# A change to a kernel

A Trainium2 kernel in raw Bass. Each change is traced through the code before it is run; then its result is given, and at the end why.

## The inputs

From the reference program:

~~~python
D_MODEL = 1024
BATCH = 1
SEQ = 256
DEPTH = 2
DEC_BATCH = 8
DEC_SEQ = 4
PAST_LEN = 2048
PAGE_SIZE = 128
N_MIXERS = 2
N_GLA_LAYERS = (DEPTH + 1) // 2
N_MLSTM_LAYERS = DEPTH // 2
N_DENSE_LAYERS = (DEPTH + 1) // 2
N_MOE_LAYERS = DEPTH // 2
QK_W = D_MODEL // 2
V_W = D_MODEL
GLA_HEADS = 4
GLA_DK = QK_W // GLA_HEADS
GLA_DV = V_W // GLA_HEADS
GLA_RANK = 16
GLA_TAU = 16.0
GLA_IN = 2 * QK_W + 2 * V_W + GLA_RANK
MLSTM_HEADS = 8
MLSTM_DK = QK_W // MLSTM_HEADS
MLSTM_DV = V_W // MLSTM_HEADS
GATE_CAP = 15.0
FORGET_BIAS = 3.0
MLSTM_IN = 2 * QK_W + 2 * V_W + 2 * MLSTM_HEADS
CHUNK = 64
D_FF = 2816
N_EXPERTS = 8
TOP_K = 2
D_FF_EXPERT = 3584
EPS = 1e-6
F32 = jnp.float32
kernel_name = 'gla_mlstm_hybrid_moe_decode_step'
~~~

The reference program's inputs, by name, type and shape:

~~~text
x_prompt: float32 [1, 256, 1024]
x_sample: float32 [8, 4, 1024]
state_gla_S: float32 [1, 8, 4, 128, 256]
state_mlstm_C: float32 [1, 8, 8, 64, 128]
state_mlstm_n: float32 [1, 8, 8, 64]
state_mlstm_m: float32 [1, 8, 8]
norm_mix: float32 [2, 1024]
norm_ffn: float32 [2, 1024]
norm_final: float32 [1024]
gla_w_in: float32 [1, 1024, 3088]
gla_w_a2: float32 [1, 16, 512]
gla_b_a: float32 [1, 512]
gla_g_norm: float32 [1, 4, 256]
gla_w_out: float32 [1, 1024, 1024]
mlstm_w_in: float32 [1, 1024, 3088]
mlstm_b_gate: float32 [1, 16]
mlstm_g_norm: float32 [1, 8, 128]
mlstm_w_out: float32 [1, 1024, 1024]
ffn_w_gu: float32 [1, 1024, 5632]
ffn_w_down: float32 [1, 2816, 1024]
moe_w_router: float32 [1, 1024, 8]
moe_b_router: float32 [1, 8]
moe_w_gu: float32 [1, 8, 1024, 7168]
moe_w_down: float32 [1, 8, 3584, 1024]
~~~

## The kernel

This version passes the check below. Parts that the changes do not touch are left out, as marked.

~~~python
from contextlib import ExitStack
import concourse.bass as bass
from concourse import mybir
F32 = mybir.dt.float32
F32R = mybir.dt.float32r
I32 = mybir.dt.int32
U32 = mybir.dt.uint32
ALU = mybir.AluOpType
ACT = mybir.ActivationFunctionType
AX_X = mybir.AxisListType.X
P = 128
D = 1024
KT = D // P
NP_, NB, NS = 256, 8, 4
NSM = NB * NS
T = NP_ + NSM
L = 128
NC = NP_ // L
TT = 3
TS = [(0, P), (P, P), (NP_, NSM)]
# ... lines 21 to 29 left out
CAP = 96
MORE = 5
ITEMS = NE + MORE + 1
SLOT = 2048
COLS = SLOT // KT
# ... lines 35 to 52 left out
STACK = 3 * NSM
# ... lines 54 to 56 left out
def bank_plan():
# ... lines 58 to 126 left out
        for tt in range(2):
# ... lines 128 to 158 left out
            for h in range(MH):
                if h == 3:
                    use("L1r7", 7)
                use(f"L1nb{h}", (0, 5, 3)[h % 3])
            for m in range(8):
                use(f"L1w{m}", 3 + m % 5)
        if layer == 0:
            use("Fss", 3)
            for f in range(FFT):
                base = 0 if (f % 2 == 0) else 4
                use(f"Fg{f}", base)
                use(f"Fu{f}", base + 1)
            for m in range(8):
                use(f"Fw{m}", [2, 3, 6, 7][m % 4])
    use("Mlog", 2)
    for kt in range(KT):
        use(f"Mx{kt}", kt % 2)
    use("Mrank", 0)
    use("Mga0", 1)
    use("Mga1", 3)
# ... lines 179 to 185 stand in the diff
LOOP_TURNS = {0: 4, 1: 4, 2: 4, 3: 4, 4: 1, 5: 1, 6: STEPS, 7: 1}
ROWS = T + CAP
MANY = 4096
def trunk_kernel(nc, ins, outs):
    uses, static_turns = bank_plan()
    (y_p, y_s, S_p, C_p, n_p, m_p, S_s, C_s, n_s, m_s) = outs
    h_rows = nc.dram_tensor("h_rows", [ROWS, D], F32, kind="Internal").ap()
    x_rows = nc.dram_tensor("x_rows", [ROWS, D], F32, kind="Internal").ap()
    with ExitStack() as ctx:
        def sb(name, shape, dt=F32):
            return ctx.enter_context(nc.sbuf_tensor(name, shape, dt))
        def sem(name):
            return ctx.enter_context(nc.semaphore(name))
        with nc.sbuf_tensor("ring", [P, RING * SLOT], F32) as ring:
            pass
        ring_lo = sb("ring_lo", [P, RING * SLOT], F32R)
        xT = sb("xT", [P, KT, T])
        with nc.sbuf_tensor("hT_split", [P, KT * T], F32R) as hT_split:
            pass
        hT = sb("hT", [P, KT, T])
        rbc = sb("rbc", [P, 2, T])
        psum = [ctx.enter_context(nc.psum_tensor(f"bank{b}", [P, 512], F32)) for b in range(8)]
        ident = sb("ident", [P, P])
        ones = sb("ones", [P, P])
        before = sb("before", [P, P])
# ... lines 211 to 219 left out
        slot_no = sb("slot_no", [P, CAP])
# ... lines 221 to 266 left out
        tab_pos = sb("tab_pos", [P, ITEMS * TT])
# ... lines 268 to 345 left out
        def es(name, shape, dt=F32):
            return expert_mem.enter_context(nc.sbuf_tensor(name, shape, dt))
        w_hi = es("w_hi", [P, SPLIT, SLOT], F32R)
        w_lo = es("w_lo", [P, SPLIT, SLOT], F32R)
        xg_hi = es("xg_hi", [P, KT, CAP], F32R)
        xg_lo = es("xg_lo", [P, KT, CAP], F32R)
        aT_hi = [es("aT_hi", [P, 4, CAP], F32R)[:, :, :]]
        aT_lo = [es("aT_lo", [P, 4, CAP], F32R)[:, :, :]]
        for n, a in enumerate((aT_hi, aT_lo)):
            at = 3 * WIDE + n * 4 * CAP
            a.append(hT_split[:, at:at + 4 * CAP].rearrange("p (f c) -> p f c", f=4))
        h_tok = es("h_tok", [P, TT, D])
        x_acc = es("x_acc", [P, TT, D])
        hT_flat = hT[0:CAP, :, :].rearrange("p k t -> p (k t)")
        sg = hT_flat[:, 0:2 * WIDE].rearrange("p (a n) -> p a n", a=2)
        act = hT_flat[:, 2 * WIDE:3 * WIDE]
        ye_hi = es("ye_hi", [CAP, D], F32R)
        ye_lo = es("ye_lo", [CAP, D], F32R)
        selT = es("selT", [CAP, TT * P], F32R)
        sel = es("sel", [P, TT, CAP])
        gate_token = es("gate_token", [P, TT, 2])
        slot_gate = es("slot_gate", [CAP, 1])
        gate_next = es("gate_next", [CAP, 1])
        pad_row = es("pad_row", [CAP, 1])
# ... lines 370 to 375 stand in the diff
        par_loaded = sem("par_loaded")
        small_loaded = sem("small_loaded")
        late_loaded = sem("late_loaded")
        x_loaded = sem("x_loaded")
        p_zero = sem("p_zero")
        qz_zero = sem("qz_zero")
        slot_loaded = [sem(f"slot_loaded{s}") for s in range(RING)]
        fhi_ready = sem("fhi_ready")
        flo_ready = sem("flo_ready")
        mlo_ready = sem("mlo_ready")
        qhi_first = sem("qhi_first")
        qlo_first = sem("qlo_first")
        hhi_ready = sem("hhi_ready")
        hlo_ready = sem("hlo_ready")
        ffa_ready = sem("ffa_ready")
        whi_ready = sem("whi_ready")
        wlo_ready = sem("wlo_ready")
        hi_ready = sem("hi_ready")
        split_used = sem("split_used")
        part_used = sem("part_used")
        bank_full = [sem(f"bank_full{b}") for b in range(8)]
        bank_free = [sem(f"bank_free{b}") for b in range(8)]
# ... lines 398 to 410 left out
        qg_ready = sem("qg_ready")
        kend_ready = sem("kend_ready")
        S_loaded = [sem(f"S_loaded{b}") for b in range(NB)]
        S_stored = sem("S_stored")
        S_last = sem("S_last")
        kb_ready = sem("kb_ready")
        kx_ready = sem("kx_ready")
        rowx_stacked = sem("rowx_stacked")
        v3hi_ready = sem("v3hi_ready")
        k3hi_ready = sem("k3hi_ready")
        k3_ready = sem("k3_ready")
        qm_ready = sem("qm_ready")
        own_done = sem("own_done")
        osq_ready = sem("osq_ready")
        mean_ready = sem("mean_ready")
        rowx_ready = sem("rowx_ready")
        f_ready = sem("f_ready")
        decay_parts_ready = sem("decay_parts_ready")
        weight_parts_ready = sem("weight_parts_ready")
        og_ready = sem("og_ready")
        thi_ready = sem("thi_ready")
# ... lines 432 to 437 stand in the diff
        outlo_ready = sem("outlo_ready")
        tanh_ready = sem("tanh_ready")
        fabs_ready = sem("fabs_ready")
        fln_ready = sem("fln_ready")
        mexpo_ready = sem("mexpo_ready")
        mexp_ready = sem("mexp_ready")
        q_half = sem("q_half")
        dmp_ready = sem("dmp_ready")
        dexp_ready = sem("dexp_ready")
        qw_ready = sem("qw_ready")
        norm_ready = sem("norm_ready")
        n_new_ready = sem("n_new_ready")
        prompt_S_stored = sem("prompt_S_stored")
        prompt_C_stored = sem("prompt_C_stored")
        small_stored = sem("small_stored")
        pad_zero = sem("pad_zero")
        tok_cleared = sem("tok_cleared")
        w_rt_scaled = sem("w_rt_scaled")
        g_loaded = sem("g_loaded")
        hg_ready = sem("hg_ready")
# ... lines 458 to 479 left out
        last_ready = sem("last_ready")
# ... lines 481 to 504 left out
        def full(name):
            b, k = uses[name]
            return bank_full[b], k + 1
        def copied(name):
            b, k = uses[name]
            return bank_free[b], k + 1
        def loop_full(b, k, i):
            return bank_full[b], i * LOOP_TURNS[b] + (static_turns[b] + k + 1)
        def loop_before(b, k, i):
            return bank_free[b], i * LOOP_TURNS[b] + (static_turns[b] + k)
# ... lines 515 to 539 left out
        QUARTER = SLOT // 4
# ... lines 541 to 565 left out
        def split_free(eng, j, i):
            if j == SPLIT - 1:
                eng.wait_ge(bank_full[YB[1]], i + static_turns[YB[1]])
# ... lines 569 to 571 left out
            else:
                kind, nth, x = expert_order[j - SPLIT]
                if kind != "d" and x == 1:
                    eng.wait_ge(*loop_full((GB if kind == "g" else UB)[nth % 2], nth // 2, i))
# ... lines 576 to 585 left out
        def turned_hi(ac, nth, i):
            ac.wait_ge(*loop_full(TB, nth, i))
            ac.activation(aT_hi[nth % 2], psum[TB][:, 0:4 * CAP].rearrange("p (f c) -> p f c", f=4), ACT.Copy).then_inc(hi_ready, 1)
        block = ctx.enter_context(nc.Block())
        @block.sync
        def _(sp):
            def small(dst, src, done=small_loaded):
                sp.dma_start(dst, src, allow_slow_non_contiguous=True).then_inc(done, 16)
            small(par_rows[0:16, :], ins["norm_mix"].rearrange("l (t p) -> (l t) p", p=P), par_loaded)
            small(par_rows[16:32, :], ins["norm_ffn"].rearrange("l (t p) -> (l t) p", p=P), par_loaded)
            small(par_rows[32:36, :], ins["gla_b_a"].rearrange("l (t p) -> (l t) p", p=P), par_loaded)
            small(par_rows[36:44, :], ins["gla_g_norm"].rearrange("l h (t p) -> (l h t) p", p=P), par_loaded)
            small(par_rows[44:52, :], ins["mlstm_g_norm"].rearrange("l h p -> (l h) p"), par_loaded)
            for i, (src, _) in enumerate(static_loads):
                dst, s = slot(i)
                if i == 3:
                    small(w_lr[:, :, :], ins["gla_w_in"][0, :, 3072:3088].rearrange("(t p) n -> p t n", p=P))
                    small(w_a2[:, :], ins["gla_w_a2"][0])
                    small(w_rt[:, :, :], ins["moe_w_router"][0].rearrange("(t p) n -> p t n", p=P))
                    small(b_rt[:, :], ins["moe_b_router"].broadcast_to([P, NE]))
                    small(g_final[:, :], ins["norm_final"].rearrange("(a n) -> a n", a=1).broadcast_to([P, D]))
                    small(b_i[:, :], ins["mlstm_b_gate"][0, 0:MH].rearrange("(h a) -> h a", a=1))
                    small(b_f[GATE_ROW:GATE_ROW + MH, :], ins["mlstm_b_gate"][0, MH:2 * MH].rearrange("(h a) -> h a", a=1))
                    small(m_chunk[:, 0, NC:NC + NB], ins["state_mlstm_m"][0].rearrange("b h -> h b"))
# ... lines 610 to 613 left out
                if 4 <= i < 8:
                    a, g = divmod(i - 4, 2)
                    small(w_gate[:, a, g, :, :], ins["mlstm_w_in"][0, a * 4 * P:(a + 1) * 4 * P, 3072 + g * MH:3072 + (g + 1) * MH]
                          .rearrange("(t p) n -> p t n", p=P), late_loaded)
                if 8 <= i < 16:
                    a, j = divmod(i - 8, 4)
                    small(n_sm[64 * a:64 * a + 64, j, :], ins["state_mlstm_n"][0].rearrange("b (j a) k -> a j k b", a=2)[a, j], late_loaded)
            w_gu, w_dn = ins["moe_w_gu"][0], ins["moe_w_down"][0]
            def load(e, j):
                kind, nth, x = expert_order[j]
                dst, s = expert_slot(j)
                if kind == "d":
                    r = nth * WIDE + x * 2 * P
                    src = w_dn[bass.ds(e, 1), r:r + 2 * P, :].rearrange("e (t p) n -> p (e t) n", p=P)
                else:
                    c = nth * WIDE + (FE if kind == "u" else 0)
                    src = w_gu[bass.ds(e, 1), x * HALF * P:(x + 1) * HALF * P, c:c + WIDE].rearrange("e (t p) n -> p (e t) n", p=P)
# ... lines 631 to 651 left out
            n_items = sp.value_load(tab_i[0:1, 15:16], min_val=NE, max_val=NE + MORE)
            with sp.Fori(NE - 1, n_items) as i:
                e = sp.value_load(tab_i[0:1, bass.ds(i, 1)], min_val=0, max_val=NE - 1)
                load_pass(i, e)
                following = sp.value_load(tab_i[0:1, bass.ds(i + 1, 1)], min_val=0, max_val=NE - 1)
                load_first(i, following)
            for n in range(2 * (TT - 1)):
                tt, half = divmod(n + 2, 2)
                t0, m = TS[tt]
                cols = slice(half * 512, (half + 1) * 512)
                dst = y_p[0, t0:t0 + m, cols] if tt < 2 else y_s.rearrange("b t d -> (b t) d")[:, cols]
                sp.wait_ge(out_ready, n + 1)
                sp.dma_start(dst, x_acc[0:m, tt, cols]).then_inc(out_stored, 16)
        @block.gpsimd
        def _(gp):
# ... lines 667 to 674 left out
            c(gp.memset(ident[:, :], 0.0))
            keep(ident[:, :], ALU.not_equal, [[-1, P]], 1, fill=1.0)
# ... lines 677 to 699 left out
            small = {"allow_small_or_imprecise_dtypes": True}
            c(gp.iota(slot_no[:, :], [[1, CAP]], int(BIG), 0, **small))
            c(gp.iota(expert_no[:, :], [[1, NE]], 0, 0, **small))
            c(gp.iota(cand_e[:, :, :], [[0, 2], [1, NE]], 0, 0, **small))
            c(gp.iota(cand_skip[:, :, :], [[CAP, 2], [0, NE]], CAP, 0, **small))
            c(gp.iota(more_no[:, :], [[1, MORE]], 1, 0, **small))
            c(gp.memset(tab_pos[:, :], 0.0))
# ... lines 707 to 812 left out
            gp.iota(gate_token[:, :, 1:2], [[P, TT], [0, 1]], -MANY, 1, **small).then_inc(tok_ready, 1)
            gp.iota(pad_row[:, :], [[0, 1]], T, 1, **small).then_inc(tok_ready, 1)
            gp.memset(turn_mark[:, :], 0.0).then_inc(marked, 1)
            gp.iota(row_now[:, :], [[0, 1]], T, 1).then_inc(tok_ready, 1)
            gp.wait_ge(tok_ready, 3)
            gp.wait_ge(scattered, 16)
            def token_rows(dram, sbuf, done, back=False):
                for tt, (t0, n) in enumerate(TS):
                    a, b = dram[t0:t0 + n, :], sbuf[0:n, tt, :]
# ... lines 822 to 832 left out
            pos3 = tab_pos[:, :].rearrange("p (i t) -> p t i", t=TT)
# ... lines 834 to 847 left out
                table_step(gp.tensor_tensor(picked[:, :, :, 0:n], picked[:, :, :, 0:n], picked[:, :, :, n:2 * n], ALU.add))
            def last_sum(out, v):
                return gp.tensor_tensor(out, picked[:, v, :, 0], picked[:, v, :, 1], ALU.add)
            last_sum(pos3[:, :, NE:NE + MORE], slice(1, 1 + TT))
            last_sum(gate3[:, :, NE:NE + MORE], slice(1 + TT, n_values))
            table_step(last_sum(tab_f[:, NE:NE + MORE], 0))
            gp.tensor_copy(tab_i[:, 0:15], tab_f[:, 0:15]).then_inc(table_ready, 1)
            gp.wait_ge(rows_zero, 16)
            gp.wait_ge(rows_stored, 96)
            n_items = gp.value_load(tab_i[0:1, 15:16], min_val=NE, max_val=NE + MORE)
            with gp.Fori(0, n_items) as i:
                gp.wait_ge(*loop_before(MB, 0, i))
                for b in YB:
                    gp.wait_ge(bank_free[b], i + (static_turns[b] + 1))
                gp.wait_ge(marked, i * 2 + 1)
                gp.tensor_tensor(turn_mark[:, :], pad_row[0:1, :], pad_row[0:1, :], ALU.add).then_inc(marked, 1)
                gp.indirect_dma_start(x_rows[:, :], bass.IndirectOffsetOnAxis(ap=row_now[:, :], axis=0), ye, None,
                                      compute_op=ALU.add).then_inc(scattered, 16)
                gp.wait_ge(*loop_before(MB, 1, i))
                gp.wait_ge(marked, i * 2 + 2)
# ... lines 868 to 873 stand in the diff
            token_rows(x_rows, x_acc, x_back, back=True)
        @block.tensor
        def _(pe):
            taken = [0]
            def begin(name):
                b, k = uses[name]
                if k:
                    pe.wait_ge(bank_free[b], k)
                return psum[b]
            def end(mm, name):
                mm.then_inc(bank_full[uses[name][0]], 1)
            pe.wait_ge(const_ready, N_FIRST)
            bk = begin("x0")
            for n in range(11):
                pe.matmul(bk[:, 0:P], ones[:, :], ident[:, :], start=True, stop=True)
            pe.wait_ge(par_loaded, 16 * 5)
            bk = begin("par")
            end(pe.transpose(bk[:, 0:52], par_rows[:, :], ident[0:52, 0:52]), "par")
            pe.wait_ge(x_loaded, 48)
            for kt in range(KT):
                bk = begin(f"x{kt}")
                for tt, (t0, n) in enumerate(TS):
                    mm = pe.transpose(bk[:, t0:t0 + n], xtok[0:n, tt, kt * P:(kt + 1) * P], ident[0:n, 0:n])
# ... lines 897 to 917 left out
            def three(out, w_hi_, w_lo_, x_hi, x_lo, first, last):
                pe.matmul(out, w_hi_, x_hi, start=first, stop=False, skip_group_check=True)
                pe.matmul(out, w_hi_, x_lo, start=False, stop=False, skip_group_check=True)
                return pe.matmul(out, w_lo_, x_hi, start=False, stop=last, skip_group_check=True)
# ... lines 922 to 929 left out
            def first_tile():
# ... lines 931 to 934 left out
                for kt in range(KT):
                    pe.wait_ge(qhi_first, kt // 2 + 1)
                    pe.wait_ge(hlo_ready, kt + 1)
                    pe.matmul(bk[:, 0:T], hi[:, kt, 0:P], mh_hi[:, kt, :], start=(kt == 0), stop=False, skip_group_check=True)
                    pe.matmul(bk[:, 0:T], hi[:, kt, 0:P], mh_lo[:, kt, :], start=False, stop=False, skip_group_check=True)
                sums = begin("L0ss")
                for q in range(4):
                    pe.wait_ge(qlo_first, q + 1)
                    for kt in (2 * q, 2 * q + 1):
                        mm = pe.matmul(bk[:, 0:T], lo[:, kt, 0:P], mh_hi[:, kt, :], start=False, stop=(kt == KT - 1), skip_group_check=True)
# ... lines 945 to 964 left out
            def value_tokens(l, s):
                for a in range(2):
                    pe.wait_ge(*copied(f"{l}vt{2 * s + a}"))
                for tt in range(TT):
                    t0, n = TS[tt][0], P if tt < 2 else STACK
                    name = f"{l}v{s}{tt}"
                    bk = begin(name)
                    for a in range(2):
                        mm = pe.transpose(bk[0:n, a * P:(a + 1) * P], vT[(2 * s + a) % 4][:, t0:t0 + n], ident[:, :])
# ... lines 974 to 1027 left out
            def token_tile(kt):
                pe.wait_ge(*copied(f"L1w{kt}"))
                bk = begin(f"Mx{kt}")
                for tt, (t0, n) in enumerate(TS):
                    mm = pe.transpose(bk[0:n, tt * P:(tt + 1) * P], xT[:, kt, t0:t0 + n], ident[:, :])
# ... lines 1033 to 1036 left out
                bk = psum[uses["Mlog"][0]]
                for tt, (t0, n) in enumerate(TS):
                    mm = pe.matmul(bk[0:n, tt * NE:(tt + 1) * NE], xT[:, kt, t0:t0 + n], w_rt[:, kt, :],
                                   start=(kt == 0 and tt == 0), stop=(kt == KT - 1), skip_group_check=True)
# ... lines 1041 to 1060 left out
            for tt, (t0, n) in enumerate(TS):
# ... lines 1062 to 1064 left out
                for h in range(GH):
                    if tt < 2:
                        mm = pe.transpose(bk[0:n, h * P:(h + 1) * P], kend[:, h, t0:t0 + n], ident[:, :])
                    else:
                        mm = pe.transpose(bk[0:STACK, h * P:(h + 1) * P], kx[:, h, :], ident[:, :])
# ... lines 1070 to 1072 left out
            for tt, (t0, n) in enumerate(TS):
# ... lines 1074 to 1076 left out
                for h in range(GH):
                    mm = pe.matmul(bk[0:n, h * n:(h + 1) * n], k0[:, h, t0:t0 + n], q0[:, h, t0:t0 + n], start=True, stop=True)
# ... lines 1079 to 1101 left out
            def update_sample1(p):
                pe.wait_ge(kb_ready, NB + p + 1)
                bk = begin(f"L1us{p}")
                for g in range(MH):
                    mm = pe.matmul(bk[:, g // 2 * MDV:(g // 2 + 1) * MDV], kb1[:, p % 2, g * P:(g + 1) * P],
                                   v3_all[:, g * MDV:(g + 1) * MDV], start=(g == 0), stop=(g == MH - 1), skip_group_check=True)
                end(mm, f"L1us{p}")
            def own_part(tt, n, scores, names, done=False):
                per = 8 // len(names)
                for half, name in enumerate(names):
                    bk = begin(name)
                    for m in range(per):
                        g = per * half + m
                        mm = pe.matmul(bk[:, m * n:(m + 1) * n], v_tok[0:n, tt, g * P:(g + 1) * P], scores(g),
                                       start=(m == 0), stop=done, skip_group_check=True)
# ... lines 1117 to 1119 left out
            def state_part(l, c, state, query):
                pe.wait_ge(*copied(f"{l}up{c - 1}a"))
                pe.wait_ge(*copied(f"{l}up{c - 1}b"))
                for half, x in enumerate("ab"):
                    name = f"{l}o{c}{x}"
                    bk = psum[uses[name][0]]
                    for m in range(4):
                        g = 4 * half + m
                        mm = pe.matmul(bk[:, m * L:(m + 1) * L], state(g), query(g), start=False, stop=True, skip_group_check=True)
# ... lines 1129 to 1148 left out
            for b in range(NB):
                pe.wait_ge(S_loaded[b], 16)
                for h in range(GH):
                    mm = pe.matmul(inter[h * NSM:(h + 1) * NSM, 0:GDV], qm0[:, b, h, :], Ss[b][:, h, :],
                                   start=(b == 0), stop=(b == NB - 1), skip_group_check=True)
# ... lines 1154 to 1159 left out
            by_half_head = psum[uses["L0o2"][0]][:, 0:8 * NSM].rearrange("p (h a t) -> p a h t", h=GH, a=2)
            for a in range(2):
                mm = pe.matmul(by_half_head[:, a], o_tok0[:, a * P:(a + 1) * P], ident[:, :],
                               start=False, stop=True, skip_group_check=True)
# ... lines 1164 to 1232 left out
            def row_tokens():
# ... lines 1234 to 1236 left out
                for tt, (t0, n) in enumerate(TS):
                    for a, r in enumerate((2, 7)):
                        c = (2 * tt + a) * MH
                        if tt < 2:
                            mm = pe.transpose(bk[0:n, c:c + MH], rows[:, r, t0:t0 + n], ident[0:MH, 0:MH])
                        else:
                            mm = pe.transpose(bk[0:STACK, c:c + MH], rowx[:, a, :], ident[0:MH, 0:MH])
# ... lines 1244 to 1248 left out
            def key_tokens(tt):
                t0, n = TS[tt]
# ... lines 1251 to 1254 left out
                for j in range(4):
                    if tt < 2:
                        mm = pe.transpose(bk[0:n, j * P:(j + 1) * P], k1[:, j, t0:t0 + n], ident[:, :])
                    else:
                        mm = pe.transpose(bk[0:STACK, j * P:(j + 1) * P], kx[:, j, :], ident[:, :])
                end(mm, f"L1kt{tt}")
            def decay(tt, part, g0, per):
                t0, n = TS[tt]
                bk = begin(f"L1db{tt}{part}")
                pe.wait_ge(decay_parts_ready, 1)
                for h in range(per):
                    mm = pe.matmul(bk[0:n, h * n:(h + 1) * n], head_row[:, g0 + h, 0:n], row_parts[:, t0:t0 + n], start=True, stop=True)
                end(mm, f"L1db{tt}{part}")
            def scores(tt, part, g0, per):
                t0, n = TS[tt]
                bk = begin(f"L1sc{tt}{part}")
                for g in range(g0, g0 + per):
                    mm = pe.matmul(bk[0:n, (g - g0) * n:(g - g0 + 1) * n], k1[:, g // 2, t0:t0 + n], qz[:, g, t0:t0 + n], start=True, stop=True)
                end(mm, f"L1sc{tt}{part}")
            def norm_steps(js):
                bk = psum[uses["L1nu"][0]]
# ... lines 1276 to 1311 left out
            den = psum[uses["L1den"][0]]
            def den_own(tt, t0, n, Pm):
                for g in range(MH):
                    pe.matmul(den[0:MH, t0:t0 + n], head_col[0:n, g, :], Pm[:, g, :], start=(tt == 0 and g == 0),
                              stop=False, skip_group_check=True)
            def inter1():
                pe.wait_ge(norm_ready, 1)
                for g in range(MH):
                    pe.matmul(den[0:MH, L:2 * L], n_cols[:, 1, g, :], qwz[:, g, L:2 * L],
                              start=False, stop=True, skip_group_check=True)
# ... lines 1322 to 1339 left out
            def own_samples():
# ... lines 1341 to 1344 left out
                for g in range(MH):
                    mm = pe.matmul(den[0:MH, NP_:T], head_col[:, g, :], qn[:, g, :], start=False, stop=True, skip_group_check=True)
# ... lines 1347 to 1349 left out
                end(pe.transpose(bk[0:4 * (NB + 1), 0:P], n_all[:, :, :].rearrange("p b j -> p (b j)"), ident[:, :]), "L1nt")
# ... lines 1351 to 1355 left out
            for b in range(NB):
                pe.wait_ge(S_loaded[b], 16 + 32)
                for j in range(4):
                    r = j % 2 * 2 * NSM
                    mm = pe.matmul(inter[r:r + 2 * NSM, j // 2 * MDV:(j // 2 + 1) * MDV], qm1[:, b, 2 * j:2 * j + 2, :], Cs[b][:, j, :],
                                   start=(b == 0 and j < 2), stop=(b == NB - 1), skip_group_check=True)
# ... lines 1362 to 1367 left out
            for a in range(2):
                mm = pe.matmul(psum[uses["L1o2"][0]][:, a * P:(a + 1) * P], o_tok1[:, a * P:(a + 1) * P],
                               ident[:, :], start=False, stop=True, skip_group_check=True)
# ... lines 1371 to 1396 left out
            pe.matmul(bk[:, 0:TT * NE], before[:, :], chosen[:, :, :], start=True, stop=False, skip_group_check=True)
            for s in range(TT):
                n = TT - s
                mm = pe.matmul(bk[:, (s + 1) * NE:(TT + 1) * NE].rearrange("p (a e) -> p a e", a=n), ones[:, :],
                               chosen[:, s, :].unsqueeze(1).broadcast_to([P, n, NE]), start=False, stop=(s == TT - 1),
                               skip_group_check=True)
            end(mm, "Mrank")
            for n in range(2):
                pe.matmul(psum[uses["Mga1"][0]][:, 0:T], ones[:, :], going[:, :], start=True, stop=True)
            def gather(bank_of):
                for half in range(2):
                    b = bank_of(half)
                    for m in range(4):
                        kt = 4 * half + m
                        for tt in range(TT):
                            mm = pe.matmul(psum[b][:, m * CAP:(m + 1) * CAP], h_tok[:, tt, kt * P:(kt + 1) * P], sel[:, tt, :],
                                           start=(tt == 0), stop=(tt == TT - 1))
                    mm.then_inc(bank_full[b], 1)
            def first_bank(half):
                begin(f"Mga{half}")
                return uses[f"Mga{half}"][0]
            pe.wait_ge(h_scaled, TT)
            pe.wait_ge(sel_ready, 1)
            gather(first_bank)
            def item_rows(out):
                for tt in range(TT):
                    mm = pe.matmul(out[0:CAP, 0:2], sel[:, tt, :], gate_token[:, tt, :], start=(tt == 0), stop=(tt == TT - 1))
                return mm
            pe.wait_ge(gates_ready, 1)
            end(item_rows(begin("Mgt")), "Mgt")
            pe.wait_ge(items_ready, 1)
            n_items = pe.value_load(tab_i[0:1, 15:16], min_val=NE, max_val=NE + MORE)
            def scatter(n, i):
                half, tt = divmod(n, TT)
                b, k = LAST[n]
# ... lines 1432 to 1439 stand in the diff
                    pe.wait_ge(bank_free[b], i + (static_turns[b] + 1))
            pe.wait_ge(pad_zero, 2)
            with pe.Fori(0, n_items) as i:
                def parts(kind, nth, x):
                    at = expert_at[kind, nth, x]
                    pe.wait_ge(wlo_ready, i * PER + (at + 1))
                    k = 2 if kind == "d" else HALF
                    return [w[:, at % SPLIT, :].rearrange("p (k n) -> p k n", k=k) for w in (w_hi, w_lo)]
                def project(kind, nth):
                    b = (GB if kind == "g" else UB)[nth % 2]
                    pe.wait_ge(*loop_before(b, nth // 2, i))
                    for x in range(2):
                        hi, lo = parts(kind, nth, x)
                        for m in range(HALF):
                            kt = x * HALF + m
                            mm = three(psum[b][0:CAP, :], xg_hi[:, kt, :], xg_lo[:, kt, :], hi[:, m, :], lo[:, m, :],
                                       kt == 0, kt == KT - 1)
                        mm.then_inc(*((split_used, 1) if x == 0 else (bank_full[b], 1)))
                def turn_act(nth):
                    pe.wait_ge(*loop_before(UB[nth % 2], nth // 2 + 1, i))
                    pe.wait_ge(*loop_before(TB, nth, i))
                    for f in range(4):
                        mm = pe.transpose(psum[TB][:, f * CAP:(f + 1) * CAP], act[:, f * P:(f + 1) * P], ident[0:CAP, 0:CAP])
                    mm.then_inc(bank_full[TB], 1)
                def down(nth, xs=(0, 1)):
                    pe.wait_ge(*loop_before(TB, nth + 1, i))
                    if nth == 0:
                        output_read(i)
                    for x in xs:
                        hi, lo = parts("d", nth, x)
                        for half in range(2):
                            c = slice(half * 512, (half + 1) * 512)
                            for m in range(2):
                                f = 2 * x + m
                                end_ = nth == STEPS - 1 and f == 3
                                mm = three(psum[YB[half]][0:CAP, :], aT_hi[nth % 2][:, f, :], aT_lo[nth % 2][:, f, :], hi[:, m, c], lo[:, m, c],
                                           nth == 0 and f == 0, end_)
                            if end_:
                                mm.then_inc(bank_full[YB[half]], 1)
                        if not end_:
                            mm.then_inc(split_used, 1)
                def next_tokens(i):
                    pe.wait_ge(gathered, i * 16 + 16)
                    for half in range(2):
                        b = GAB[half]
                        pe.wait_ge(*loop_before(b, 3, i))
                        for m in range(4):
                            kt = 4 * half + m
                            mm = pe.transpose(psum[b][:, m * CAP:(m + 1) * CAP], xg_tok[:, kt * P:(kt + 1) * P], ident[0:CAP, 0:CAP])
                        mm.then_inc(bank_full[b], 1)
                for b in GAB:
                    pe.wait_ge(*loop_before(b, 0, i))
                project("g", 0)
                project("u", 0)
                for nth in range(1, STEPS):
                    project("g", nth)
                    turn_act(nth - 1)
                    if nth == 3:
                        pe.wait_ge(sel_ready, i + 2)
                        pe.wait_ge(*loop_before(MB, 0, i))
                        item_rows(psum[MB]).then_inc(bank_full[MB], 1)
                    project("u", nth)
                    if nth < STEPS - 1:
                        down(nth - 1)
                next_tokens(i)
                down(STEPS - 2, (0,))
                turn_act(STEPS - 1)
# ... lines 1507 to 1517 stand in the diff
        def _(ac):
            chain = [0]
            def step(ins_):
                chain[0] += 1
                ins_.then_inc(a_chain, 1)
                ac.wait_ge(a_chain, chain[0])
            def take(name):
                b, k = uses[name]
                ac.wait_ge(bank_full[b], k + 1)
                return psum[b]
            def free(ins_, name):
                ins_.then_inc(bank_free[uses[name][0]], 1)
            one, zero = one_col[:, 0:1], one_col[:, 1:2]
            for tt in range(2):
                ac.dma_start(xtok[:, tt, :], ins["x_prompt"][0, tt * P:(tt + 1) * P, :]).then_inc(x_loaded, 16)
            ac.dma_start(xtok[0:NSM, 2, :], ins["x_sample"].rearrange("b t d -> (b t) d")).then_inc(x_loaded, 16)
            def square(kt):
                ac.activation(hT[:, kt, :], xT[:, kt, :], ACT.Square, bias=zero).then_inc(sq_ready, 1)
            def norm(i, name, source, readers, dst, late=1, between=(), inside={}):
                if readers:
# ... lines 1538 to 1596 left out
            def values(l, after):
                for s in range(D // COLS):
                    cols = slice(s * COLS, (s + 1) * COLS)
                    for tt in range(2):
                        name = f"{l}v{s}{tt}"
                        free(ac.activation(v_tok[:, tt, cols], take(name)[:, 0:COLS], ACT.Copy), name)
                    bk = take(f"{l}v{s}2")
                    ac.activation(v_tok[0:NSM, 2, cols], bk[0:NSM, 0:COLS], ACT.Copy)
                    ac.activation(v3[:, cols], bk[0:STACK, 0:COLS], ACT.Copy).then_inc(v3hi_ready, 1)
# ... lines 1606 to 1632 left out
            def first_quarter(q):
                raw, hi, _ = split_parts(0, 0)
                cols = slice(q * QUARTER, (q + 1) * QUARTER)
                ac.wait_ge(slot_loaded[0], 16)
                ac.activation(hi[:, cols], raw[:, cols], ACT.Copy).then_inc(qhi_first, 1)
# ... lines 1638 to 1644 left out
            for kt in range(KT):
# ... lines 1646 to 1649 left out
                ac.activation(hT[:, kt, :], xT[:, kt, :] if kt in (0, 3) else psum[kt][:, 0:T], ACT.Square, bias=zero).then_inc(sq_ready, 1)
# ... lines 1651 to 1744 left out
            def decay_exp(tt):
                n = TS[tt][1]
# ... lines 1747 to 1797 left out
            for kt in range(KT):
# ... lines 1799 to 1801 left out
                cols = slice(kt * P, (kt + 1) * P)
                ac.activation(x_acc[:, 0:2, cols], bk[:, 0:2 * P].rearrange("p (a b) -> p a b", a=2), ACT.Copy)
                free(ac.activation(x_acc[0:NSM, 2, cols], bk[0:NSM, 2 * P:3 * P], ACT.Copy), f"Mx{kt}")
                if kt in (KT - 3, KT - 1):
                    part, cols = (0, slice(0, (kt + 1) * P)) if kt < KT - 1 else (1, slice((KT - 2) * P, D))
                    ac.wait_ge(*copied(f"Mx{kt}"))
                    ac.wait_ge(*copied(f"Mx{kt - 1}"))
                    for tt, (t0, n) in enumerate(TS):
                        ac.activation(squares[0:n, tt, cols], x_acc[0:n, tt, cols], ACT.Square, bias=zero[0:n],
# ... lines 1811 to 1815 left out
            for tt, (t0, n) in enumerate(TS):
# ... lines 1817 to 1828 left out
            n_items = ac.value_load(tab_i[0:1, 15:16], min_val=NE, max_val=NE + MORE)
            def read_output(i, out):
                ac.wait_ge(scattered, i * 16 + 16)
                for half in range(2):
                    b = YB[half]
                    ac.wait_ge(bank_full[b], i + static_turns[b])
                    ac.wait_ge(*loop_before(b, 0, i))
                    yield b, ac.activation(out[:, half * 512:(half + 1) * 512], psum[b][0:CAP, :], ACT.Copy, scale=slot_gate[:, 0:1])
            def next_hi(i):
                for half in range(2):
                    ac.wait_ge(*loop_full(GAB[half], 3, i))
                    ac.activation(xg_hi[:, 4 * half:4 * half + 4, :],
                                  psum[GAB[half]][:, 0:4 * CAP].rearrange("p (k c) -> p k c", k=4), ACT.Copy).then_inc(hi_ready, 1)
            ac.wait_ge(pad_zero, 2)
            with ac.Fori(0, n_items) as i:
                for j in range(1, PER):
                    weight_hi(j, i)
                    due = expert_order[j - SPLIT] if j >= SPLIT else None
                    if j == SPLIT - 1:
                        for b, ins_ in read_output(i, ye):
                            ins_.then_inc(bank_free[b], 1)
# ... lines 1850 to 1852 left out
                    if due and due[0] == "g" and due[2] == 1:
                        t = due[1]
                        b = GB[t % 2]
                        ac.wait_ge(*loop_full(b, t // 2, i))
                        ac.wait_ge(*loop_before(UB[t % 2], t // 2, i))
                        ac.activation(sg[:, t % 2, :], psum[b][0:CAP, :], ACT.Silu, bias=zero[0:CAP]).then_inc(bank_free[b], 1)
# ... lines 1859 to 1861 left out
            for b, ins_ in read_output(n_items, ye_hi):
                ins_.then_inc(ye_hi_ready, 1)
            step(ac.activation(st[:, 5, :], par[:, 0:TT], ACT.Abs_reciprocal_sqrt, bias=zero))
            for i, (b, k) in enumerate(LAST):
                half, tt = divmod(i, TT)
                n, cols = TS[tt][1], slice(half * 512, (half + 1) * 512)
                ac.wait_ge(*loop_before(b, k + 1, n_items))
                ac.activation(h_tok[0:n, tt, cols], x_acc[0:n, tt, cols], ACT.Square, bias=zero[0:n], scale=D ** -0.5,
# ... lines 1870 to 1883 left out
        def _(ve):
            chain = [0]
            def step(ins_):
                chain[0] += 1
                ins_.then_inc(v_chain, 1)
                ve.wait_ge(v_chain, chain[0])
            def take(name):
                b, k = uses[name]
                ve.wait_ge(bank_full[b], k + 1)
                return psum[b]
            def free(ins_, name):
                ins_.then_inc(bank_free[uses[name][0]], 1)
# ... lines 1896 to 1945 left out
            def values_lo(l, n_before, s):
# ... lines 1947 to 1949 left out
                free(ve.tensor_tensor(v, psum[uses[name][0]][NSM:2 * NSM, 0:COLS], v.bitcast(F32), ALU.subtract), name)
# ... lines 1951 to 1990 left out
            for q in range(4):
                cols = slice(q * QUARTER, (q + 1) * QUARTER)
                ve.wait_ge(qhi_first, q + 1)
                ve.tensor_tensor(lo[:, cols], raw[:, cols], hi[:, cols].bitcast(F32), ALU.subtract).then_inc(qlo_first, 1)
            def turned_rows(kts):
                for kt in kts:
                    ve.wait_ge(sq_ready, kt + 1)
                    free(ve.tensor_copy(xT[:, kt, :], psum[kt][:, 0:T]), f"x{kt}")
# ... lines 1999 to 2078 left out
            for tt in range(TT):
                n = TS[tt][1]
# ... lines 2081 to 2128 left out
            ve.tensor_copy(m_chunk[:, 2, 0:1], rows[:, 2, 0:1]).then_inc(bank_free[uses["L0ns"][0]], 1)
# ... lines 2130 to 2211 left out
            def both(out, x, y, op):
                for t0, t1_, c0, n in ((0, NP_, 0, NC), (NP_, T, NC, NB)):
                    w = (t1_ - t0) // n
                    ins_ = ve.tensor_tensor(rows[:, out, t0:t1_].rearrange("p (c t) -> p c t", c=n),
                                            rows[:, x, t0:t1_].rearrange("p (c t) -> p c t", c=n),
# ... lines 2217 to 2269 left out
            def decay_rows(tt):
                n = TS[tt][1]
# ... lines 2272 to 2280 left out
            def decay_mask(tt):
                n = TS[tt][1]
# ... lines 2283 to 2285 left out
            def decay_scores(tt):
                n = TS[tt][1]
# ... lines 2288 to 2374 left out
            def clear_rows(h):
                if h == 5:
                    ve.memset(selT[:, :].bitcast(F32), 0.0).then_inc(pad_zero, 1)
# ... lines 2378 to 2392 left out
            def token_gain(kt):
                ve.wait_ge(*copied(f"Mx{kt}"))
                cols = slice(kt * P, (kt + 1) * P)
                ve.tensor_tensor(h_tok[:, 0:2, cols], x_acc[:, 0:2, cols], g_ffn[:, cols].unsqueeze(1).broadcast_to([P, 2, P]), ALU.mult)
                ve.tensor_tensor(h_tok[0:NSM, 2, cols], x_acc[0:NSM, 2, cols], g_ffn[0:NSM, cols], ALU.mult).then_inc(hg_ready, 1)
# ... lines 2398 to 2413 left out
            for tt, (t0, n) in enumerate(TS):
# ... lines 2415 to 2428 left out
            step(ve.tensor_tensor(oh1[:, :, :], e_no, spread(top_f[:, :, 0:1]), ALU.is_equal))
            step(ve.tensor_tensor(oh2[:, :, :], e_no, spread(top_f[:, :, 1:2]), ALU.is_equal))
# ... lines 2431 to 2433 left out
            pos3 = tab_pos[:, :].rearrange("p (i t) -> p t i", t=TT)
            stt(pos3[:, :, 0:NE], bk[:, 0:TT * NE].rearrange("p (t e) -> p t e", t=TT), BIG, chosen[:, :, :], ALU.add, ALU.mult)
            free_step(ve.tensor_copy(count[:, :], bk[:, TT * NE:(TT + 1) * NE]), "Mrank")
            def select(at, ready):
                for tt in range(TT):
                    ins_ = ve.tensor_scalar(sel[:, tt, :], slot_no[:, :], tab_pos[:, at(tt)], None, ALU.is_equal)
# ... lines 2440 to 2464 left out
            ve.tensor_tensor(pick[:, :, :], o16.unsqueeze(1).broadcast_to([P, MORE, 2 * NE]),
                             more_no[:, :].unsqueeze(2).broadcast_to([P, MORE, 2 * NE]), ALU.is_equal).then_inc(pick_ready, 1)
# ... lines 2467 to 2476 left out
            def next_rows(bk):
                ve.tensor_copy(gate_next[:, :], bk[0:CAP, 0:1])
# ... lines 2479 to 2481 left out
            n_items = ve.value_load(tab_i[0:1, 15:16], min_val=NE, max_val=NE + MORE)
            def add_piece(n, i):
                half, tt = divmod(n, TT)
                b, k = LAST[n]
                m = TS[tt][1]
                ve.wait_ge(*loop_full(b, k, i))
                o = x_acc[0:m, tt, half * 512:(half + 1) * 512]
                ve.tensor_tensor(o, o, psum[b][0:m, :], ALU.add).then_inc(bank_free[b], 1)
            def output_lo(half):
                b = YB[half]
                cols = slice(half * 512, (half + 1) * 512)
                ve.wait_ge(ye_hi_ready, half + 1)
                stt(ye_lo[:, cols], psum[b][0:CAP, :], slot_gate[:, 0:1], ye_hi[:, cols].bitcast(F32), ALU.mult, ALU.subtract)\
                    .then_inc(ye_lo_ready, 1)
            def turned_lo(nth, i):
                ve.wait_ge(hi_ready, i * HI_TURNS + (2 + nth + 1 + (2 if nth == STEPS - 1 else 0)))
                ve.tensor_tensor(aT_lo[nth % 2], psum[TB][:, 0:4 * CAP].rearrange("p (f c) -> p f c", f=4),
                                 aT_hi[nth % 2].bitcast(F32), ALU.subtract).then_inc(bank_free[TB], 1)
            with ve.Fori(0, n_items) as i:
                for j in range(1, PER):
                    due = expert_order[j - SPLIT] if j >= SPLIT else None
                    if due and due[0] == "u" and due[2] == 1:
                        t = due[1]
                        b = UB[t % 2]
                        ve.wait_ge(*loop_before(GB[t % 2], t // 2 + 1, i))
                        ve.wait_ge(*loop_full(b, t // 2, i))
                        ve.tensor_tensor(act[:, :], sg[:, t % 2, :], psum[b][0:CAP, :], ALU.mult).then_inc(bank_free[b], 1)
                    weight_lo(j, i)
                    if due and due[0] == "g" and due[2] == 1 and due[1]:
                        turned_lo(due[1] - 1, i)
                    if due == ("g", 1, 0):
                        ve.wait_ge(table_ready, 1)
                        ve.tensor_copy(gate_token[:, :, 0:1], tab_gate[:, bass.ds(i * TT + TT, TT)].unsqueeze(2))
                        select(lambda tt: bass.ds(i * TT + (TT + tt), 1), sel_ready)
                    if due == ("g", 4, 0):
                        ve.wait_ge(*loop_full(MB, 0, i))
                        ve.wait_ge(scattered, i * 16 + 32)
                        ve.tensor_copy(slot_gate[:, :], gate_next[:, :])
                        ve.tensor_copy(row_now[:, :], row_next[:, :]).then_inc(row_taken, 1)
                        ve.wait_ge(row_taken, i + 1)
                        next_rows(psum[MB]).then_inc(bank_free[MB], 1)
                    if due == ("u", STEPS - 1, 1):
                        turned_lo(STEPS - 1, i)
                        for half in range(2):
# ... lines 2526 to 2537 stand in the diff
                add_piece(n, n_items)
            ve.wait_ge(fsq_ready, TT + 1)
            ve.tensor_tensor(x_acc[:, 0, :], x_acc[:, 0, :], g_final[:, :], ALU.mult).then_inc(g_applied, 1)
            ve.wait_ge(fsq_ready, 2 * TT)
            stt(st[:, 4, :], st[:, 0, :], EPS, st[:, 1, :], ALU.add, ALU.add).then_inc(fmean_ready, 1)
            ve.wait_ge(fmean_ready, 1)
            ve.wait_ge(finv_ready, 1)
            polish(st[:, 4, :], st[:, 5, :], st[:, 3, :], lambda ins_: ins_.then_inc(fr_ready, 1))
            ve.wait_ge(fr_ready, 1)
            for tt in range(1, TT):
                for half in range(2):
                    n, cols = TS[tt][1], slice(half * 512, (half + 1) * 512)
                    stt(x_acc[0:n, tt, cols], x_acc[0:n, tt, cols], st[0:n, 5, tt:tt + 1], g_final[0:n, cols], ALU.mult, ALU.mult)\
                        .then_inc(out_ready, 1)
_INS = ["x_prompt", "x_sample", "state_gla_S", "state_mlstm_C", "state_mlstm_n", "state_mlstm_m",
        "norm_mix", "norm_ffn", "norm_final", "gla_w_in", "gla_w_a2", "gla_b_a", "gla_g_norm", "gla_w_out",
        "mlstm_w_in", "mlstm_b_gate", "mlstm_g_norm", "mlstm_w_out", "ffn_w_gu", "ffn_w_down",
        "moe_w_router", "moe_b_router", "moe_w_gu", "moe_w_down"]
_OUTS = [(1, NP_, D), (NB, NS, D), (1, 1, GH, P, GDV), (1, 1, MH, 64, MDV), (1, 1, MH, 64), (1, 1, MH),
         (1, NB, GH, P, GDV), (1, NB, MH, 64, MDV), (1, NB, MH, 64), (1, NB, MH)]
# ... lines 2558 to 2573 left out
~~~

## The check

Each version is built for the chip and then run in the instruction-level simulator with its race detector on. The run must end, and the outputs must be finite and agree with the reference within bounds. A version can fail by a data race, a semaphore race, a deadlock, NaN or inf, wrong values, a read of memory that it has not written, or a refusal by the build. The simulator fills memory that was never written with NaN and refuses most reads of bytes that still belong to an earlier tile.

## Change 1, to the kernel above

~~~diff
--- before.py
+++ after.py
@@ -179,7 +179,7 @@
     use("Mgt", 7)
     return uses, turns
 GB, UB, YB, TB, MB = (0, 1), (2, 3), (4, 5), 6, 7
-LAST = ((GB[0], 0), (GB[1], 0), (UB[0], 0), (UB[1], 0), (TB, 0), (MB, 1))
+LAST = ((GB[0], 0), (GB[1], 0), (UB[0], 0), (UB[1], 0), (TB, 0), (MB, 0))
 GAB = (GB[1], UB[1])
 GATE_ROW = 32
 LOW_ROW = 32
@@ -370,6 +370,7 @@
         row_next = es("row_next", [CAP, 1], U32)
         row_now = es("row_now", [CAP, 1], U32)
         turn_mark = es("turn_mark", [1, 1])
+        token_no = sel[0:CAP, :, :].rearrange("p a c -> p (a c)")
         xT_flat = xT[0:CAP, :, :].rearrange("p k t -> p (k t)")
         xg_tok, ye = xT_flat[:, 0:D], xT_flat[:, D:2 * D]
         const_ready = sem("const_ready")
@@ -432,6 +433,7 @@
         tlo_ready = sem("tlo_ready")
         gatehi_ready = sem("gatehi_ready")
         gatelo_ready = sem("gatelo_ready")
+        numbered = sem("numbered")
         ohi_ready = sem("ohi_ready")
         olo_ready = sem("olo_ready")
         outhi_ready = sem("outhi_ready")
@@ -868,6 +870,7 @@
                 gp.tensor_tensor(turn_mark[:, :], pad_row[0:1, :], pad_row[0:1, :], ALU.add).then_inc(marked, 1)
                 gp.indirect_dma_start(xg_tok, None, h_rows[:, :], bass.IndirectOffsetOnAxis(ap=row_next[:, :], axis=0))\
                     .then_inc(gathered, 16)
+            gp.iota(token_no, [[1, T]], 0, 0, **small).then_inc(numbered, 1)
             gp.wait_ge(scattered, n_items * 16 + 16)
             gp.wait_ge(marked, n_items * 2 + 1)
             gp.tensor_tensor(turn_mark[:, :], pad_row[0:1, :], pad_row[0:1, :], ALU.add).then_inc(marked, 1)
@@ -1432,8 +1435,9 @@
                 pe.wait_ge(ye_lo_ready, half + 1)
                 pe.wait_ge(*loop_before(b, k, i))
                 cols = slice(half * 512, (half + 1) * 512)
-                pe.matmul(psum[b][:, :], selT[:, tt * P:(tt + 1) * P], ye_hi[:, cols], start=True, stop=False, skip_group_check=True)
-                pe.matmul(psum[b][:, :], selT[:, tt * P:(tt + 1) * P], ye_lo[:, cols], start=False, stop=True,
+                t0, m = TS[tt]
+                pe.matmul(psum[b][0:m, :], selT[:, t0:t0 + m], ye_hi[:, cols], start=True, stop=False, skip_group_check=True)
+                pe.matmul(psum[b][0:m, :], selT[:, t0:t0 + m], ye_lo[:, cols], start=False, stop=True,
                           skip_group_check=True).then_inc(bank_full[b], 1)
             def output_read(i):
                 for b in YB:
@@ -1507,11 +1511,6 @@
                 down(STEPS - 2, (1,))
                 down(STEPS - 1)
             pe.wait_ge(last_ready, 1)
-            pe.wait_ge(*loop_before(MB, 0, n_items))
-            for tt in range(TT):
-                mm = pe.transpose(psum[MB][0:CAP, tt * P:(tt + 1) * P], sel[:, tt, :], ident[:, :])
-            mm.then_inc(bank_full[MB], 1)
-            pe.wait_ge(*loop_before(MB, 1, n_items))
             for n in range(6):
                 scatter(n, n_items)
         @block.scalar
@@ -2526,12 +2525,10 @@
                             ve.wait_ge(hi_ready, i * HI_TURNS + (2 + STEPS - 1 + half + 1))
                             tokens_lo(half, psum[GAB[half]]).then_inc(bank_free[GAB[half]], 1)
                 weight_lo(0, i + 1)
-            for tt in range(TT):
-                ins_ = ve.tensor_scalar(sel[:, tt, :], slot_no[:, :], tab_pos[:, bass.ds(n_items * TT + (tt - TT), 1)], None, ALU.is_equal)
-            ins_.then_inc(last_ready, 1)
+            step(ve.tensor_copy(gate_next[:, :], row_now[:, :]))
+            ve.wait_ge(numbered, 1)
+            ve.tensor_scalar(selT[:, 0:T], token_no, gate_next[:, 0:1], None, ALU.is_equal).then_inc(last_ready, 1)
             output_lo(0)
-            ve.wait_ge(*loop_full(MB, 0, n_items))
-            ve.tensor_copy(selT[:, :], psum[MB][0:CAP, 0:TT * P]).then_inc(bank_free[MB], 1)
             output_lo(1)
             ve.wait_ge(x_back, 48)
             for n in range(6):
~~~

### Trace

1. The hunks, in order.
   - `LAST`: the last entry goes from turn 1 to turn 0 of bank 7 (MB).
   - `token_no`: a view of `sel[0:CAP]`, flattened to [96, 3*96 = 288].
   - New semaphore `numbered`.
   - GpSimd, after its loop: an iota writes 0..287 into `token_no` and increments `numbered`.
   - `scatter`: stationary operand `selT[:, t0:t0+m]`, output `psum[b][0:m, :]`.
   - TensorE, after its loop: two MB waits, three transposes and one `bank_full[MB]` increment removed.
   - VectorE, after its loop: rebuilding `sel` and copying MB to `selT` are removed. `row_now` is copied into `gate_next`, then compared with `token_no` into `selT[:, 0:T]`, incrementing `last_ready`.

2. MB turn counts, with s = `static_turns[7]` and N = `n_items`. `LOOP_TURNS[7]` is 1.
   - In trip i, TensorE runs `item_rows(psum[MB])` after `loop_before(MB, 0, i)`, which is free >= i+s, and raises full to i+s+1. `next_rows(psum[MB])` raises free to i+s+1. Trip 0 gives s+1 and trip N-1 gives N+s on both.
   - After the loop, scatter n=5 has (7, 0). It waits for free >= N+s, which the last `next_rows` supplies.
   - Its second matmul raises full to N+s+1. `add_piece(5, N)` waits for `loop_full(7, 0, N)` = N+s+1, and raises free to N+s+1.
   - ScalarE waits on `loop_before(b, k + 1, n_items)` = N+s+1. It reads `LAST`, so it moves with the table.
   The old extra turn is gone from producer and consumers alike, so no printed count is left one high or low.

3. Waits removed with the transposes: `loop_before(MB, 0, N)` reappears inside scatter n=5. `loop_full(MB, 0, N)` on VectorE protected only the copy that is gone. `pe.wait_ge(last_ready, 1)` remains, and it now follows the write of `selT` itself.

4. Does `row_now` hold the last item's rows? Before the loop `row_now` holds the iota T+p, and the static `Mgt` turn forms item 0's numbers.
   - Trip 0: the DMA scatters with the pad rows. VectorE waits `scattered >= i*16 + 32` and copies `row_next` (item 0) into `row_now`. `next_rows` then prepares item 1.
   - Trip 3: the DMA scatters item 2, then `row_now` becomes item 3.
   - Trip N-1: the DMA scatters item N-2, then `row_now` becomes item N-1.
   The old code compared `tab_pos` at `n_items * TT + (tt - TT)`, which is item N-1. The same item is meant.

5. Are these numbers comparable with 0..287? `gate_token[:, :, 1:2]` holds 128*tt + p - 4096, and `item_rows` sums it through `sel`, so a filled slot sees t - 4096. What follows `gate_next` in `next_rows` is left out. However, `row_now` already addresses `x_rows` rows for the indirect scatter, and `token_rows` lays `x_rows` out by t0 = 0, 128, 256, so its values must be token rows. Pads start at T=288 in the visible `pad_row` iota and `ROWS = T + CAP`. A pad value 288..383 equals no entry of 0..287, so its column stays zero. All values are exact in fp32, and the copy from U32 to F32 converts.

6. Columns of `selT`. The old layout put tile tt at 128*tt and the new layout puts token t at column t. Slices: 0:128, 128:256, 256:288. The first two coincide with the old ones. The third gives M=32 and writes `psum[b][0:32, :]`. `add_piece` reads `psum[b][0:m, :]` with m=32, so rows 32..127, now unwritten, are not read. Each matmul has K=96 and N=512, one bank. The first uses `start=True`. The Trainium skill's PSUM page states that such a matmul clears bits over the bank in the quadrants it writes; that is quadrant 0 here, exactly where the second accumulates.

7. Is overwriting `sel` from GpSimd safe against TensorE's last read? In trip N-1, VectorE's `select` writes `sel` and raises `sel_ready`. TensorE waits `sel_ready, i + 2` and runs `item_rows`, which raises `bank_full[MB]` on its last matmul. VectorE waits for that, and `next_rows` raises `bank_free[MB]` to N+s. GpSimd in the same trip waits `loop_before(MB, 1, i)` = i+s+1 = N+s before its gather. The iota comes after it on GpSimd. The initial `gather` reads precede the loop on TensorE, whose matmuls complete in order. No later trip of `select` exists, and the rebuild of `sel` after the loop was removed. This reuse is closed.

8. Is `token_no` written before VectorE reads it? `ve.wait_ge(numbered, 1)` stands before `tensor_scalar`, and the single increment is attached to the iota. All 96x288 entries are covered: partitions 0..95, TT*CAP = 288 contiguous F32 elements. `small` is the dictionary in the same GpSimd function, which supplies the allowance for float output. `token_no` is defined after `sel` at trace time.

9. `gate_next` reuse. Its last reader is `slot_gate <- gate_next` and its last writer is `next_rows`, both in trip N-1 on VectorE. Could the later overwrite collide with one still in flight? After `next_rows`, its `bank_free[MB]` increment releases GpSimd's gather, `gathered` releases `next_tokens`, and those bank fills release ScalarE's `next_hi`. VectorE waits on `hi_ready` at `2 + STEPS - 1 + half + 1` before ending the trip. The overwrite therefore follows completion. `row_now` was awaited through `row_taken`. The read after the copy is covered: `step` waits on `v_chain`, and the VectorE page warns that the automatic DRAIN after every DVE op does not make a same-engine read-after-write safe. No printed loop line uses `step`, so its static count stays valid.

10. `selT`: its earlier write is the `memset` on VectorE long before. The printed TensorE loop has no `selT` operand, and VectorE's new write follows loop products of TensorE. Any reader in left-out lines is earlier than the loop. Operand legality: F32 input, a [96, 1] F32 pointer scalar, all starting at partition 0, F32R output as in the old copy. `output_lo` still uses `slot_gate`, which is untouched.

11. Could the new wait form a cycle? VectorE waits for GpSimd to leave its loop. GpSimd's last trip needs ScalarE's YB frees, the last scatter's preceding marks, and `next_rows`, all inside the loop. The iota precedes the waits on `scattered` and `marked`. GpSimd needs nothing from VectorE's tail. TensorE then receives `last_ready`, and `ye_lo_ready` from `output_lo`. No cycle forms.

12. Remaining: one semaphore more, with the full total resting on left-out lines, and no added SBUF. The riskiest new access is GpSimd's overwrite of `sel`, closed by `gp.wait_ge(*loop_before(MB, 1, i))` in the last trip. The forecast is that the check passes with the same selection matrix, built directly.

Verdict before the run: it passes the check (chance of passing: 88 in 100).

### Result

The version passed the check.

## Why change 1 passed

A near version deadlocked:

~~~text
DeadlockException: Deadlock detected!
simulate(): machine quiescent with 15 timeline(s) still parked — deadlock:
  Core 0: DVE waits for PE, PE waits for DVE.
  The program has branches, so an instruction said to be still to come may never run.
  Core 0: DVE is stuck at I-9315 (TensorTensor, kernel.py:2488): bank_full7 (Sem134) is 39 and must be >= 41. PE I-6593 (Matmult, kernel.py:1440) would add 1, but comes 1 instruction after I-6592, where PE is stuck.
  Core 0: PE is stuck at
~~~

From that version to this one:

~~~diff
--- before.py
+++ after.py
@@ -180,5 +180,5 @@
     return uses, turns
 GB, UB, YB, TB, MB = (0, 1), (2, 3), (4, 5), 6, 7
-LAST = ((GB[0], 0), (GB[1], 0), (UB[0], 0), (UB[1], 0), (TB, 0), (MB, 1))
+LAST = ((GB[0], 0), (GB[1], 0), (UB[0], 0), (UB[1], 0), (TB, 0), (MB, 0))
 GAB = (GB[1], UB[1])
 GATE_ROW = 32
~~~

The easiest place to break was the turn count of bank 7. The change deletes the three transposes into `psum[MB]`, their `bank_full[MB]` increment, and the `selT` copy that raised `bank_free[MB]`. `LAST` therefore has to move by one turn, and `(MB, 0)` does that for `scatter`, `add_piece` and the ScalarE wait on `loop_before(b, k + 1, n_items)` together.

The near version differs only in keeping `(MB, 1)`. Its VectorE waits on `loop_full(MB, 1, N)` = N+s+2, printed as 41, so N+s = 39, which is the printed value of `bank_full7`. `scatter(5, N)` waits on `loop_before(MB, 1, N)` = N+s+1 = 40 frees, while the loop supplies 39. The PE matmul would bring `bank_full7` only to 40, still short of 41. The PE line is cut off, so that PE stands at this wait is likely rather than shown.

With `(MB, 0)` the wait is 39 frees and the full count 40, both reachable. The rule comes from the code (`loop_full`, `loop_before`) and is confirmed by the message.

The other risk, `token_no` overwriting `sel`, is closed by `gp.wait_ge(*loop_before(MB, 1, i))` in the last trip and by `ve.wait_ge(numbered, 1)`.

The trace in hindsight. The forecast was right. Step 2 decided it: its counts N+s for the scatter's wait and N+s+1 for `add_piece` become 39 and 40 with the message's numbers. No step that the forecast rests on is found false. Step 5 has one slip of wording: in `selT` the slot is the partition and the token the column, so for a pad it is the row, not the column, that stays zero. Step 5 rested partly on the left-out lines of `next_rows`, for how t - 4096 becomes a token row; step 9's "last reader" of `gate_next` rests on the same lines; step 10 relied on left-out lines for earlier readers of `selT`, and step 12 for the semaphore total. The pass settles these doubts for the build, the race detector and the values in the simulator; a chip run is not run.

To carry over. When a change deletes a producer and its consumer from a bank's turn sequence, recount that bank's full and free totals after the loop, and check that every table entry naming a later turn of that bank moves down by the same amount.
